# A change to a kernel

A Trainium2 kernel in Tile. Each change is traced through the code before it is run; then its result is given, and at the end why.

## The inputs

From the reference program:

~~~python
D_MODEL = 1024
BATCH = 1
SEQ = 512
DEPTH = 2
DEC_BATCH = 1
DEC_SEQ = 256
PAST_LEN = 128
D_MIX = D_MODEL
N_GROUPS = 4
W_GROUP = D_MIX // N_GROUPS
H_A = 4
NOPE_A = 64
ROPE_A = 32
V_A = W_GROUP // H_A
Q_LORA = 192
KV_LORA = 128
H_B = 4
DK_B = 32
DV_B = W_GROUP // H_B
W_C = W_GROUP
H_C = 4
BW_C = W_C // H_C
CONV_W = 4
CONV_PAD_L = CONV_W // 2
LRU_C = 8.0
H_D = 4
KV_H_D = 2
HD_D = W_GROUP // H_D
GRID_W = 64
ROPE_THETA = 500000.0
ROPE_FRAC = 4
MLA_ROPE_THETA = 10000.0
AXIAL_THETA = 10000.0
Q_BLOCK = 128
EPS = 1e-6
IN_SIZES = (Q_LORA, KV_LORA, ROPE_A, W_GROUP,
            H_B * 2 * DK_B, H_B * 2 * DK_B, H_B * DV_B, W_GROUP,
            W_C, W_GROUP,
            H_D * HD_D, KV_H_D * HD_D, KV_H_D * HD_D, W_GROUP)
N_IN = sum(IN_SIZES)
kernel_name = 'hybrid_hymba_encoder_two_groups'
~~~

The reference program's inputs, by name, type and shape:

~~~text
x_prompt: float32 [1, 512, 1024]
x_sample: float32 [1, 256, 1024]
c_prompt: float32 [1, 1024]
c_sample: float32 [1, 1024]
ada_w: float32 [2, 1024, 3072]
ada_b: float32 [2, 3072]
norm_g: float32 [2, 1024]
w_in: float32 [2, 1024, 2912]
mla_q_norm: float32 [2, 192]
mla_w_uq: float32 [2, 192, 384]
mla_kv_norm: float32 [2, 128]
mla_w_ukv: float32 [2, 128, 512]
diff_lambda: float32 [2, 4, 32]
diff_subln: float32 [2, 64]
lru_conv_w: float32 [2, 4, 256]
lru_conv_b: float32 [2, 256]
lru_wa: float32 [2, 2, 4, 64, 64]
lru_ba: float32 [2, 2, 256]
lru_wx: float32 [2, 2, 4, 64, 64]
lru_bx: float32 [2, 2, 256]
lru_lambda: float32 [2, 2, 256]
gqa_q_norm: float32 [2, 64]
gqa_k_norm: float32 [2, 64]
w_out: float32 [2, 1024, 1024]
final_norm: float32 [1024]
~~~

## The kernel

This version passes the check below. Parts that the changes do not touch are left out, as marked.

~~~python
import math
from contextlib import ExitStack
import numpy as np
import concourse.bass as bass
import concourse.tile as tile
from concourse import mybir
from concourse._compat import with_exitstack
F32 = mybir.dt.float32
F32R = mybir.dt.float32r
I32 = mybir.dt.int32
BF16 = mybir.dt.bfloat16
AF = mybir.ActivationFunctionType
ALU = mybir.AluOpType
AX = mybir.AxisListType
P = 128
D = 1024
KC = 8
T = 768
NT = 6
DEPTH = 2
EPS = 1e-6
GRP = ((0, 512), (512, 256))
GTILES = ((0, 1, 2, 3), (4, 5))
# ... lines 24 to 30 stand in the diff
KORD = (6, 7, 4, 5, 0, 1, 2, 3)
F_D, F_A, F_B, F_C = ((0.897, 1.178), (0.494, 0.213), (1.2, 1.393), (1.833, 0.976))
# ... lines 33 to 40 stand in the diff
KQ, KN, EN_K = ((0, 0), (1, 1), "v")
EN_Z, EN_ZK = ("a", "v")
# ... lines 43 to 52 stand in the diff
for _n, _s in (("qa", 192), ("kva", 128), ("kra", 32), ("ga", 256), ("qb", 256), ("kb", 256),
               ("vb", 256), ("gb", 256), ("xc", 256), ("gc", 256), ("qd", 256), ("kd", 128),
# ... lines 55 to 63 stand in the diff
    dbg = dbg or {}
# ... lines 65 to 85 stand in the diff
        if not box:
            t = sb([P, 2, 256], dt, tag="b")
            box.extend([t[:, 1], t[:, 0]])
        return box.pop()
    def pair(g):
        box = []
        return gt(g, box), gt(g, box)
    def act(out, in_, f=AF.Copy, **kw):
        return nc.scalar.activation(out, in_, f, **kw)
    V = nc.vector
    G = nc.gpsimd
# ... lines 97 to 107 left out
    V.scalar_tensor_tensor(ct_, ct_, 1.0, cT, op0=ALU.add, op1=ALU.mult)
    cs = sb([P, KC, 32])
    G.memset(cs, 0.0)
    V.tensor_scalar(cs[:, :, 0:2], ct_, 0.5, None, op0=ALU.mult)
    sum4 = sb([P, 2])
    nc.sync.dma_start(sum4, I["sum4"])
    PRA = sb([P, DEPTH, PR_N])
    nc.sync.dma_start(PRA, I["PR"])
    ident = sb([P, P])
    nc.sync.dma_start(ident, I["ident"])
# ... lines 118 to 125 stand in the diff
        sh = sb([P, n], I32, tag="rs_s", bufs=3)
        V.tensor_single_scalar(sh, v.bitcast(I32), 1, op=ALU.logical_shift_right)
        y = sb([P, n], tag=tag, bufs=bufs)
        V.tensor_scalar(y.bitcast(I32), sh, -1.0, float(0x5F3759DF), op0=ALU.mult, op1=ALU.add)
        t = sb([P, n], tag="rs_t", bufs=3)
        for _ in range(3):
            V.scalar_tensor_tensor(t, y, -0.5, y, op0=ALU.mult, op1=ALU.mult)
            V.tensor_tensor(t, t, v, op=ALU.mult)
            V.scalar_tensor_tensor(y, t, 1.5, y, op0=ALU.add, op1=ALU.mult)
# ... lines 135 to 138 left out
        V.tensor_single_scalar(sh, u.bitcast(I32), 1, op=ALU.logical_shift_right)
# ... lines 140 to 148 left out
        G.tensor_scalar(v, ss, scale, EPS, op0=ALU.mult, op1=ALU.add)
        return rsqrt(v, n, tag, bufs)
    def copy(e, dst, src):
        if e == "a":
            act(dst, src)
        else:
            V.tensor_copy(dst, src)
    def scaled(e, dst, src, f):
        if e == "a":
            act(dst, src, AF.Copy, scale=f)
        else:
            (G if e == "g" else V).tensor_scalar(dst, src, f, None, op0=ALU.mult)
    turn = {}
    def engine(es):
        turn[es] = i = turn.get(es, -1) + 1
        return {"g": G, "v": V}[es[i % len(es)]]
    def split_w(w, shape, th="wh", tl="wl", eng="g"):
# ... lines 166 to 168 left out
        engine(eng).tensor_tensor(lo, w, hi.bitcast(F32), op=ALU.subtract)
# ... lines 170 to 175 left out
        acc = ps("acc")
# ... lines 177 to 181 left out
    def ada_affine(l, PR, A, B, deep=None):
        for j in (0, 2, 1, 3):
            def evac(acc):
                row = sb([P, 512], tag="tmp")
                V.tensor_copy(row, acc)
                tr = ps("tr")
# ... lines 188 to 206 left out
                b2 = sb([2, 512], tag="t5")
                nc.sync.dma_start(b2, I["adabg"][l, :, c].to_broadcast([2, 512]))
                row = sb([P, 512], tag="tmp")
                V.tensor_copy(row, acc)
                rows = ps("acc")
# ... lines 212 to 219 left out
            w = sb([P, kg, ncol], tag="ws")
# ... lines 221 to 232 left out
    def sumsq(x, ss):
        junk = sb([P, 512], BF16, tag="tmp")
        act(junk[:, :x.shape[1]], x, AF.Square, accum_out=ss)
    def norm_half(x, ss):
        sumsq(x, ss[:, 0:1])
        V.tensor_scalar(ss[:, 0:1], ss[:, 0:1], -1.0 / D, -EPS, op0=ALU.mult, op1=ALU.add)
    def norm_whole(x, ss):
        sumsq(x, ss[:, 1:2])
        V.scalar_tensor_tensor(ss[:, 1:2], ss[:, 1:2], -1.0 / D, ss[:, 0:1], op0=ALU.mult, op1=ALU.add)
        return rsqrt_neg(ss[:, 1:2])
# ... lines 243 to 249 stand in the diff
            act(f[:, :n], tr[:, :n], AF.Identity, scale=A[:, k, g:g + 1], bias=B[:, k, g:g + 1])
            hi, lo = pair(g)
            if EN_M[k % len(EN_M)] == "a":
# ... lines 253 to 255 left out
            engine(EN_ML).tensor_tensor(lo, f[:, :n], hi.bitcast(F32), op=ALU.subtract)
            h[0][k], h[1][k] = hi, lo
    PR = PRA[:, 0]
    A, B = (sb([P, KC, 2], tag="ada" + c, bufs=2) for c in "AB")
# ... lines 260 to 264 left out
    V.tensor_tensor(ab, ab, lam, op=ALU.max)
# ... lines 266 to 268 left out
    V.tensor_scalar(dn, e, 2.0, None, op0=ALU.add)
    V.reciprocal(dn, dn)
    s = sb([P, DEPTH, 4])
    V.tensor_tensor(s, e, dn, op=ALU.mult)
    s2 = sb([P, DEPTH, 4])
    V.tensor_tensor(s2, s, s, op=ALU.mult)
# ... lines 275 to 277 left out
        V.tensor_tensor(pl, pl, s2, op=ALU.mult)
        V.tensor_scalar(pl, pl, 1.0 / k, None, op0=ALU.add)
    V.tensor_tensor(pl, pl, s, op=ALU.mult)
    nm = sb([P, DEPTH, 4])
    V.tensor_scalar(nm, lam, -1.0, 0.0, op0=ALU.mult, op1=ALU.max)
    V.scalar_tensor_tensor(pl, pl, 2.0, nm, op0=ALU.mult, op1=ALU.add)
# ... lines 284 to 298 left out
    for step in START:
# ... lines 300 to 307 left out
        else:
            _, g, hf = step
# ... lines 310 to 313 left out
    for l in range(DEPTH):
        if l:
            PR = PRA[:, l]
        BR = sb([P, BR_N], tag="pt")
        nc.sync.dma_start(BR, I["BR"][l])
        raw = sb([P, 2, 4, 64], tag="rot")
        nc.sync.dma_start(raw, I["rope64"])
        Ct = sb([P, 4, 2, 64], tag="pt")
        St = sb([P, 4, 2, 64], tag="pt")
        for qk in range(2):
            for i, dst in enumerate((Ct, St)):
                g = BR[:, BR_GQ + 128 * qk + 64 * i:BR_GQ + 128 * qk + 64 * (i + 1)]
                engine(EN_C).tensor_tensor(dst[:, :, qk], raw[:, i], g.unsqueeze(1).to_broadcast([P, 4, 64]), op=ALU.mult)
        lam_init = 0.8 - 0.6 * math.exp(-0.3 * l)
        lp = sb([P, 2, 32], tag="lp")
        dl = BR[:, BR_DL:BR_DL + 128].rearrange("p (a b d) -> p a b d", a=2, b=2)
        V.tensor_tensor(lp, dl[:, :, 0], dl[:, :, 1], op=ALU.mult)
        ls = sb([P, 2], tag="ls")
        V.tensor_reduce(ls, lp, axis=AX.X, op=ALU.add)
        act(ls, ls, AF.Exp)
# ... lines 334 to 345 stand in the diff
            return load_split(
                lambda q: I["wt"][l, :, base + q * 2 * ncol:base + (q + 1) * 2 * ncol].rearrange(
                    "p (k c) -> p k c", k=2), 4, 2, ncol, eng=EN_T)
        def token_chunk(ci, evac, loaded=None):
            ncol = TCH[ci][1]
            his, los = loaded or token_load(ci)
            for tt in range(NT):
                acc = ps("acc")
                g = 0 if tt < 4 else 1
                s = slice(tt * P - GRP[g][0], (tt + 1) * P - GRP[g][0])
# ... lines 356 to 364 left out
        def feat_tile(m, evac, loaded=None):
            his, los = loaded or feat_load(m)
            for g, (t0, n) in enumerate(GRP):
                acc = ps("acc")
# ... lines 369 to 371 left out
                evac(g, t0, n, acc)
                yield
        def split_evac(hi, lo, src, scale=None):
            if scale is None:
# ... lines 376 to 379 left out
                V.scalar_tensor_tensor(lo, src, scale, hi.bitcast(F32), op0=ALU.mult, op1=ALU.subtract)
        og = [[None] * KC for _ in range(2)]
# ... lines 382 to 388 stand in the diff
                    t = sb([P, 512], tag="tmp")
# ... lines 390 to 396 stand in the diff
                        V.tensor_tensor(d, d, t[:, :n], op=ALU.mult)
                for i, _ in enumerate(feat_tile(2 + 2 * br + m, evac, w)):
                    if i == 0 and m == 0 and ahead:
                        w = feat_load(2 + 2 * br + 1)
                    yield
                if m == 0 and not ahead:
                    w = feat_load(2 + 2 * br + 1)
        def gate_mul(br, m, g, o, f=ALU.mult):
            n = GRP[g][1]
            k = 2 * br + m
            dump(f"o{l}_{br}_{m}_{g}", o[:, :n])
            if og[g][k] is None:
# ... lines 409 to 420 stand in the diff
                b = ps("s")
                views = [b[:, :256], b[:, 256:]]
            for i in range(2):
                scores(views[i], h2 * 2 + i)
            if n == 512:
                for i in range(2):
                    V.tensor_reduce(mx[:, i:i + 1], views[i], axis=AX.X, op=ALU.min)
            else:
# ... lines 429 to 458 stand in the diff
                e[0] -= 1
            while late and late[0][0] <= 0:
                late.pop(0)[1]()
            pipe.append(job)
# ... lines 463 to 479 stand in the diff
                    pass
# ... lines 481 to 502 stand in the diff
            return both, [[both[h // 2][g][:, :, 64 * (h % 2):64 * (h % 2) + 64] for g in range(2)] for h in range(nh)]
        def v_evac(both, tt, src):
            g, i0 = (0, tt) if tt < 4 else (1, tt - 4)
            for i, vt in enumerate(both):
                copy(EN_V[i % len(EN_V)], vt[g][:, i0], src[:, P * i:P * i + P])
        def transposed(src, g, rows=P):
            tr = ps("tr")
            for i, tt in enumerate(GTILES[g]):
                nc.tensor.transpose(tr[:rows, i * P:(i + 1) * P], src(tt), ident)
            return tr
        def gqa():
            qr = sb([P, NT, 256], tag="rot")
            kr = sb([P, NT, 256], tag="rot")
            ssq = sb([P, NT, 4], tag="ssq")
            ssk = sb([P, NT, 2], tag="ssk")
            both, Vs = v_tiles(2)
            def rope64(dst, z, ss, tt, qk, nh):
                z3 = z.rearrange("p (h d) -> p h d", h=nh)
                zs = z.rearrange("p (h r d) -> p h r d", r=2, d=32)[:, :, ::-1, :]
                sq = sb([P, 256], tag="t1")
# ... lines 523 to 525 left out
                st = St[:, POS[tt], qk].rearrange("p (r d) -> p r d", r=2).unsqueeze(1).to_broadcast([P, nh, 2, 32])
                a = sb([P, 256], tag="t1")
                V.tensor_tensor(a[:, :nh * 64].rearrange("p (h d) -> p h d", h=nh), z3, ct, op=ALU.mult)
                b = sb([P, 256], tag="t1")
# ... lines 530 to 552 left out
                    kn = sb([P, 128], tag="t1")
# ... lines 554 to 567 left out
            st = {}
            for g in GO_D:
                n = GRP[g][1]
                for p in range(2):
                    tr = transposed(lambda tt: kr[:, tt, p * P:(p + 1) * P], g)
                    kh, kl = pair(g)
                    split_evac(kh[:, :n], kl[:, :n], tr[:, :n], -64 ** -0.5)
                    tr = transposed(lambda tt: qr[:, tt, p * P:(p + 1) * P], g)
                    Q = pair(g)
                    for j, q in enumerate(Q):
                        split_evac(q[:64, :n], q[64:, :n], tr[64 * j:64 * j + 64, :n])
                    st[g, p] = kh, kl, Q
            def scores(out, qt, q, kh, kl):
                s = q[:, qt * P:(qt + 1) * P]
                nc.tensor.matmul(out, s, kh, start=True, stop=False)
# ... lines 583 to 595 stand in the diff
            def evac_v(tt, acc):
                v_evac(both, tt, acc)
            yield from token_chunk(2, evac_v)
            qr = sb([P, NT, 256], tag="rot")
            kr = sb([P, NT, 256], tag="rot")
            def mk(dst):
                def evac(tt, acc):
                    copy(EN_Q, dst[:, tt], acc[:, :256])
                    z = dst[:, tt].rearrange("p (s d) -> p s d", s=8)[:, :, 0:8]
                    zs = dst[:, tt].rearrange("p (s r d) -> p s r d", s=8, d=4)[:, :, 0:2, :][:, :, ::-1, :]
                    R = engine(EN_X)
# ... lines 607 to 612 left out
                    R.tensor_tensor(z, a, b, op=ALU.add)
                return evac
            yield from token_chunk(3, mk(qr))
            yield from token_chunk(4, mk(kr))
            def stacks(cp, s, g):
                n = GRP[g][1]
                sl = slice(32 * s, 32 * s + 32)
                q, k = pair(g)
                for i, src in enumerate((cp[0], cp[0], cp[1])):
                    nc.sync.dma_start(q[32 * i:32 * i + 32, :n].bitcast(F32), src[sl, :n].bitcast(F32))
# ... lines 623 to 650 stand in the diff
                    box2 = []
                    os_ = [gt(g, box2, F32) for _ in range(2)]
                    dens = sb([P, n // P, 4], tag="dens", bufs=2)
                    for half in range(2):
                        box = []
                        def cp(half=half, box=box, g=g, n=n):
                            if not box:
                                for src, scale in ((qr, None), (kr, -32 ** -0.5)):
                                    tr = transposed(lambda tt: src[:, tt, half * P:(half + 1) * P], g)
# ... lines 660 to 668 stand in the diff
                ss = ps("tr")
                for m in range(2):
                    sq = sb([P, 512], tag="tmp")
                    act(sq[:, :n], os_[m][:, :n], AF.Square)
                    for i in range(nt):
                        c = i * 4 + 2 * m
                        nc.tensor.matmul(ss[:, c:c + 2], sq[:, i * P:(i + 1) * P], bones, start=True, stop=True)
                v = sb([P, nt * 4], tag="s2")
                d = dens.rearrange("p t h -> p (t h)")
                V.scalar_tensor_tensor(v, d, EPS, d, op0=ALU.mult, op1=ALU.mult)
                V.scalar_tensor_tensor(v, ss[:, :nt * 4], 1.0 / 64, v, op0=ALU.mult, op1=ALU.add)
# ... lines 680 to 698 stand in the diff
            lat = [pair(g) + pair(g) + pair(g) for g in range(2)]
            rq = [None] * NT
            def evac(tt, acc):
                g = 0 if tt < 4 else 1
                qh, ql, (ch, cl) = lat[g][0:4:2], lat[g][1:4:2], lat[g][4:6]
                z = sb([P, 320], tag="pt")
                copy(EN_Z, z, acc[:, :320])
                ss = sb([P, 2], tag="ssa", bufs=2)
                j = sb([P, 256], tag="t1")
# ... lines 708 to 711 left out
                zk = sb([P, 256], tag="t1")
                scaled(EN_ZK, zk[:, :128], z[:, 192:], r[:, 1:2])
                tr = ps("tr")
# ... lines 715 to 732 left out
            qr = [sb([P, NT, 192], tag="rot") for _ in range(2)]
            both, Vs = v_tiles(4)
# ... lines 735 to 738 left out
                    acc = ps("acc")
                    mm3(acc[:, :256], ch[:, s], cl[:, s], wkvh[0][:, 0, 256:], wkvl[0][:, 0, 256:], True, True)
                    v_evac(both, tt, acc)
                    acc = ps("acc")
# ... lines 743 to 759 left out
            def keys(g, p, kp):
                n = GRP[g][1]
                ch, cl = lat[g][4:6]
                acc = ps("tr")
                mm3(acc[:, :n], wkvh[0][:, 0, p * P:(p + 1) * P], wkvl[0][:, 0, p * P:(p + 1) * P], ch, cl, True, True)
                K = []
                for j in range(2):
                    kh, kl = pair(g)
                    split_evac(kh[:64], kl[:64], acc[64 * j:64 * j + 64, :n], -96 ** -0.5)
                    nc.sync.dma_start(kh[64:96].bitcast(F32), kp[:32].bitcast(F32))
                    nc.sync.dma_start(kl[64:96].bitcast(F32), kp[32:64].bitcast(F32))
                    K.append((kh, kl))
                return K
            def scores(out, qt, qh, ql, kh, kl):
                s = slice(qt * P, (qt + 1) * P)
                mm3(out, qh[:96, s], ql[:96, s], kh[:96], kl[:96], True, True)
# ... lines 776 to 784 stand in the diff
                                tr = transposed(lambda tt: kpe[:, tt], g, 32)
                                kp.append(gt(g, []))
                                split_evac(kp[0][:32], kp[0][32:64], tr[:32, :n], -96 ** -0.5)
                            if not K:
                                K.extend(keys(g, p, kp[0]))
                            qh, ql = pair(g)
# ... lines 791 to 799 stand in the diff
            for i in range(2):
                w = sb([P, 4, P], tag="ws")
                nc.sync.dma_start(w, I["wlru"][l, :, 4 * i:4 * i + 4])
                wm.append(split_w(w, [P, 4, P], "pt", "pt"))
            c4, c2, hb = c4s[:, l], c2s[:, l], hbs[:, l]
            hbox = [], []
            for ct in range(2):
                xvs = [gt(g, [], F32) for g in range(2)]
                def evac(g, t0, n, acc):
                    xp = sb([P, n + 3], tag="tmp")
                    G.memset(xp[:, :2], 0.0)
# ... lines 811 to 814 left out
                    V.tensor_scalar(xv, xp[:, :n], cw[:, 0:1], PR[:, PR_CB + ct:PR_CB + ct + 1],
                                    op0=ALU.mult, op1=ALU.add)
                    for j in range(1, 4):
                        V.scalar_tensor_tensor(xv, xp[:, j:j + n], cw[:, j:j + 1], xv, op0=ALU.mult, op1=ALU.add)
                yield from feat_tile(ct, evac)
                mid = []
                for g, (t0, n) in enumerate(GRP):
# ... lines 822 to 824 left out
                    engine(EN_L).tensor_tensor(xl, xv, xh.bitcast(F32), op=ALU.subtract)
                    r_, i_, E = (sb([P, 2, n], tag="p") for _ in range(3))
# ... lines 827 to 833 stand in the diff
                        c = d * 2 + ct
                        act(E[:, d], r_[:, d], AF.Exp, scale=c4[:, c:c + 1], bias=c4[:, c:c + 1])
                        ins = act(r_[:, d], r_[:, d], AF.Tanh, scale=c2[:, c:c + 1], bias=c2[:, c:c + 1])
                    V.scalar_tensor_tensor(r_, E, 1.0, r_, op0=ALU.add, op1=ALU.mult)
                    V.tensor_scalar(E, r_, 1.0, None, op0=ALU.add)
                    V.scalar_tensor_tensor(r_, r_, 2.0, r_, op0=ALU.add, op1=ALU.mult)
                    V.scalar_tensor_tensor(i_, i_, 1.0, xv.unsqueeze(1).to_broadcast([P, 2, n]),
                                           op0=ALU.add, op1=ALU.mult)
                    mid.append((i_, E, r_))
                with tc.issue_after(ins.ins):
                    for _, _, u in mid:
# ... lines 845 to 863 left out
        def w_half(hf, slots):
            for k, (tl, th) in zip(KORD, slots):
                w = sb([P, 512], tag="ws")
                nc.sync.dma_start(w, I["wo"][l, hf, :, k * 512:(k + 1) * 512])
                W[hf, k] = split_w(w, [P, 512], th, tl, EN_W)
                yield
        kpe = sb([P, NT, 32], tag="kpe")
        jobs = {}
        posted = []
        def chain(*gens):
            for g in gens:
                yield from g
        def take(gen, n=10 ** 6):
# ... lines 877 to 902 stand in the diff
            A, B = (sb([P, KC, 2], tag="ada" + c, bufs=2) for c in "AB")
            ada.append(ada_affine(l + 1, PRA[:, l + 1], A, B))
        ada = chain(*ada, ada_gate(l))
        def mixed(brs, ahead):
            for br in brs:
                gen = gates(br, ahead)
                while True:
                    n = 0
                    for _ in range(2):
                        if next(gen, 0) is None:
                            n += 1
                            yield
                    if n == 0:
                        break
# ... lines 917 to 923 stand in the diff
        rot_acc[:] = ROT_B
# ... lines 925 to 930 left out
        rot_acc[:] = ["acc"]
        xsrc = I["x"] if l == 0 else xd
        xs = [[None, None] for _ in range(NT)]
        sst = [None] * NT
        last = l + 1 == DEPTH
# ... lines 936 to 938 left out
        def w_out(g, hf):
            c = slice(hf * 512, (hf + 1) * 512)
            bc = sb([P, 512], tag="b")
# ... lines 942 to 954 left out
                    acc = ps("acc")
# ... lines 956 to 958 left out
                    t = sb([P, 512], tag="tmp")
# ... lines 960 to 986 left out
        def rest():
            while ga not in posted:
                yield
            if last:
                fnt = sb([P, D], tag="p")
                nc.sync.dma_start(fnt, I["fn"])
                fn[:] = fnt[:, :512], fnt[:, 512:]
            yield from split_o(1, ga)
            yield from w_out(ga, 0)
# ... lines 996 to 1003 stand in the diff
        big = [sb([P, 3, 512], F32R, tag="rot") for _ in range(2)]
        take(w_half(1, [("b", "b")] * 2 + [(big[0][:, i], big[1][:, i]) for i in range(3)] + [("pt", "pt")] * 3))
        rot_acc[:] = ROT_C
# ... lines 1007 to 1009 left out
        rot_acc[:] = ["acc"]
        H = Hn
def _rope_tab(half, theta, pos):
    e = (np.arange(half, dtype=np.float32) / np.float32(half)).astype(np.float64)
    inv = np.power(np.float64(theta), -e).astype(np.float32)
# ... lines 1015 to 1019 left out
def _layout(inp):
# ... lines 1021 to 1025 left out
    out["rope8"] = np.stack([_tok(np.concatenate([c, c], 1)), _tok(np.concatenate([-s, s], 1))], 1)
    c, s = _rope_tab(16, 10000.0, pos)
    out["rope32"] = np.stack([_tok(np.concatenate([c, c], 1)), _tok(np.concatenate([-s, s], 1))], 1)
    cr, sr = _rope_tab(16, 10000.0, pos // 64)
    cc, sc = _rope_tab(16, 10000.0, pos % 64)
    out["rope64"] = np.stack([_tok(np.concatenate([cr, cc, cr, cc], 1)),
                              _tok(np.concatenate([-sr, -sc, sr, sc], 1))], 1)
    sum4 = np.zeros((4, 32, 2), np.float32)
    sum4[:, :2] = np.eye(2)
    out["sum4"] = sum4.reshape(P, 2)
    bones = np.zeros((P, 2), np.float32)
# ... lines 1037 to 1046 stand in the diff
    aw = f["ada_w"]
    out["ada"] = aw.reshape(DEPTH, KC, P, 6, 512).transpose(0, 3, 2, 1, 4).reshape(DEPTH, 6, P, KC * 512)
    ab = f["ada_b"]
    out["adabg"] = ab[:, None, 2 * D:]
    PR = np.zeros((DEPTH, P, PR_N), np.float32)
    colT = lambda a: a.reshape(DEPTH, -1, P).transpose(0, 2, 1)
    PR[:, :, PR_NG:PR_NG + 8] = colT(f["norm_g"])
    PR[:, :, PR_SH:PR_SH + 8] = colT(ab[:, :D])
    PR[:, :, PR_SC:PR_SC + 8] = colT(ab[:, D:2 * D])
    PR[:, :, PR_CW:PR_CW + 8] = f["lru_conv_w"].reshape(DEPTH, 4, 2, P).transpose(0, 3, 2, 1).reshape(DEPTH, P, 8)
    PR[:, :, PR_CB:PR_CB + 2] = colT(f["lru_conv_b"])
    for o, n in ((PR_BA, "lru_ba"), (PR_BX, "lru_bx"), (PR_LAM, "lru_lambda")):
# ... lines 1059 to 1064 stand in the diff
    for i, n in enumerate(("gqa_q_norm", "gqa_k_norm")):
        g = f[n][:, _PERM64]
# ... lines 1067 to 1073 stand in the diff
        o, s = OFF[n]
        c = np.arange(o, o + s)
# ... lines 1076 to 1078 left out
    tc_cols = [cols("qd"), np.concatenate([cols("kd"), cols("vd"), cols("kra")]), cols("vb"), cols("qb"), cols("kb"),
               np.concatenate([cols("qa"), cols("kva")])]
    out["wt"] = np.concatenate([w[:, :, c].reshape(DEPTH, KC, P, len(c)).transpose(0, 2, 1, 3).reshape(DEPTH, P, -1)
                                for c in tc_cols], 2)
    fc = np.concatenate([cols(n) for n in ("xc", "ga", "gb", "gc", "gd")])
# ... lines 1084 to 1089 left out
    wl = np.zeros((DEPTH, P, 8, P), np.float32)
    for gi, n in enumerate(("lru_wa", "lru_wx")):
        for d in range(2):
            for h in range(4):
                o = 64 * (h % 2)
                wl[:, o:o + 64, gi * 4 + d * 2 + h // 2, o:o + 64] = f[n][:, d, h]
    out["wlru"] = wl
    wo = f["w_out"]
    out["wo"] = wo.reshape(DEPTH, KC, P, 2, 512).transpose(0, 3, 2, 1, 4).reshape(DEPTH, 2, P, KC * 512)
    out["fn"] = np.repeat(f["final_norm"][None], P, axis=0)
    return {k: np.ascontiguousarray(v) for k, v in out.items()}
def kernel(**inputs):
# ... lines 1102 to 1108 stand in the diff
    with tile.TileContext(nc) as tc:
        body(tc, I, O)
# ... lines 1111 to 1113 left out
~~~

## The check

Each version is built for the chip and then run in the instruction-level simulator with its race detector on. The run must end, and the outputs must be finite and agree with the reference within bounds. A version can fail by a data race, a semaphore race, a deadlock, NaN or inf, wrong values, a read of memory that it has not written, or a refusal by the build. The simulator fills memory that was never written with NaN and refuses most reads of bytes that still belong to an earlier tile. Tile gives a tile its slot at its first write; tiles of one tag take their slots in the order in which the code first writes them, while other ready work may be reordered; a deadlock over slots is found when the kernel is built. The race detector takes semaphore waits and drains, with what follows from them, as order. Queue order serves between TensorE's matmuls and transposes, except in the row-tile case below; on another engine it does not order a compute instruction's write after an earlier compute instruction's read, whatever the distance. It also counts as data races, when nothing orders them, two engines on one PSUM bank and 32-partition quadrant, reads included; two matmuls from different row tiles of one tiling mode into one bank and quadrant; and two Pool instructions in which different Q7 cores both read or both write the same 16 partitions, the cores being counted from each operand's start partition. A wait on an engine's compute instruction covers its earlier compute instructions. Most reads of SBUF or PSUM bytes last written under another tensor's name are refused, padding included.

## Change 1, to the kernel above

~~~diff
--- before.py
+++ after.py
@@ -24,7 +24,7 @@
 POS = (0, 1, 2, 3, 0, 1)
 ROT_A = ["s", "tr", "acc"]
 WO_ORD = ((1, 0), (0, 1), (1, 1))
-ROT_B = ["acc", "tr"]
+ROT_B = ["acc", "tr", "s"]
 START = (("x", 0), ("x", 1), ("w", 0), ("w", 2), ("w", 1), ("w", 3), ("a",), ("a",), ("h", 0, 0), ("a",), ("a",), ("h", 0, 1), ("h", 1, 0), ("h", 1, 1))
 ROT_C = ["s", "tr", "acc"]
 GO_D, GO_A, GO_B = ((0, 1), (0, 1), (0, 1))
@@ -33,8 +33,6 @@
 MIX_A, MIX_B = (((3,), (3,)), ((0, 2, 1), (2, 0, 1)))
 SPL = ((3, 0), (0, 0), (2, 0), None, (3, 1), (0, 1), (2, 1))
 LATE = (3, 4)
-LAG_D, LAG_A, LAG_B = ((1, 1), (1, 1), (1, 2))
-FINE_D, FINE_A, FINE_B = ((1, 1), (1, 1), (0, 1))
 DUE_D, DUE_A, DUE_B = ((0, 0), (0, -3), (0, 2))
 PRE_D, PRE_A, PRE_B, UP_AT = ((0, 0), (0, 0), (0, 0), (5, 5))
 EN_C, EN_N, EN_ML = ("gv", "va", "vvvg")
@@ -43,10 +41,10 @@
 EN_Q = "v"
 EN_X, EN_Y = ("v", "vvg")
 EN_L = "g"
-EN_E, EN_V = ("aav", "a")
+EN_E, EN_V = ("av", "a")
 ADA_T = ("wh", "wl") * 4
 EN_T, EN_F, EN_W, EN_A = ("gvv", "gggv", "ggv", "gv")
-EN_P, EN_D, EN_M = ("va", "vv", "va")
+EN_M = "va"
 TCH = (("qd", 256), ("kdvd", 288), ("vb", 256), ("qb", 256), ("kb", 256), ("a", 320))
 OFF = {}
 _o = 0
@@ -55,9 +53,9 @@
                ("vd", 128), ("gd", 256)):
     OFF[_n] = (_o, _s)
     _o += _s
-PR_NG, PR_SH, PR_SC, PR_CW, PR_CB, PR_BA, PR_BX, PR_LAM, PR_QN, PR_KN, PR_N = (
-    0, 8, 16, 24, 32, 34, 38, 42, 46, 48, 49)
-BR_GQ, BR_DL, BR_SUB, BR_N = 0, 256, 384, 448
+PR_NG, PR_SH, PR_SC, PR_CW, PR_CB, PR_BA, PR_BX, PR_LAM, PR_QN, PR_KN, PR_SUB, PR_N = (
+    0, 8, 16, 24, 32, 34, 38, 42, 46, 48, 49, 50)
+BR_GQ, BR_DL, BR_N = 0, 256, 384
 @with_exitstack
 def body(ctx, tc, I, O, dbg=None):
     nc = tc.nc
@@ -65,21 +63,23 @@
     pool = ctx.enter_context(tc.tile_pool(name="sb", bufs=1))
     ppool = ctx.enter_context(tc.tile_pool(name="ps", bufs=2, space=bass.MemoryType.PSUM))
     dpool = ctx.enter_context(tc.tile_pool(name="dr", bufs=1, space=bass.MemoryType.DRAM))
-    BUFS = {"ws": 4, "wh": 6, "wl": 6, "b": 47, "p": 6, "pt": 6, "rot": 2, "tmp": 2, "t1": 4}
+    BUFS = {"ws": 4, "wh": 6, "wl": 6, "b": 49, "p": 7, "pt": 6, "pt2": 2, "rot": 2, "tmp": 2, "t1": 4}
     cnt = [0]
     def sb(shape, dt=F32, tag=None, bufs=None):
         cnt[0] += 1
         nm = f"{tag or 'c'}_{cnt[0]}"
         tag = tag or nm
         return pool.tile(list(shape), dt, name=nm, tag=tag, bufs=bufs or BUFS.get(tag, 1))
-    PBUFS = {"acc": 2, "s": 2, "tr": 3, "pv": 1}
-    rot_acc = ["acc"]
+    PBUFS = {"acc": 2, "s": 2, "tr": 2, "tr2": 1}
+    rot_acc, rot_mod = ["acc"], ["s", "tr"]
     def ps(tag):
         cnt[0] += 1
-        if tag == "acc":
-            rot_acc.append(rot_acc.pop(0))
-            tag = rot_acc[-1]
-        return ppool.tile([P, 512], F32, name=f"{tag}_{cnt[0]}", tag=tag, bufs=PBUFS[tag])
+        rot = {"acc": rot_acc, "mod": rot_mod}.get(tag)
+        if rot:
+            rot.append(rot.pop(0))
+            tag = rot[-1]
+        shape = [P, 2, 512] if tag == "tr2" else [P, 512]
+        return ppool.tile(shape, F32, name=f"{tag}_{cnt[0]}", tag=tag, bufs=PBUFS[tag])
     def gt(g, box, dt=F32R):
         if g == 0:
             return sb([P, 512], dt, tag="b")
@@ -118,8 +118,6 @@
     c8 = sb([P, 2, 4, 8])
     c32 = sb([P, 2, 4, 32])
     bones = sb([P, 2])
-    Z = sb([P, 512])
-    G.memset(Z, 0.0)
     xd = dpool.tile([T, D], F32, name="xd", tag="xd")
     gd = dpool.tile([2 * DEPTH, D], F32, name="gd", tag="gd")
     def rsqrt(v, n, tag="rs_y", bufs=3):
@@ -243,7 +241,7 @@
     def modulate(g, xns, A, B, h, ks=range(KC)):
         t0, n = GRP[g]
         for k in ks:
-            tr = ps("tr")
+            tr = ps("mod")
             for i, xn in enumerate(xns):
                 nc.tensor.transpose(tr[:, i * P:(i + 1) * P], xn[k // 4][:, (k % 4) * P:(k % 4 + 1) * P], ident)
             f = sb([P, 512], tag="tmp")
@@ -334,12 +332,8 @@
         nlam = sb([P, 1], tag="nlam")
         V.tensor_tensor(nlam, ls[:, 1:2], ls[:, 0:1], op=ALU.subtract)
         V.tensor_scalar(nlam, nlam, -lam_init, None, op0=ALU.add)
-        subS = sb([P, 2, P], tag="subS")
-        nc.sync.dma_start(subS, I["sel4"])
-        s4 = subS.rearrange("p a (b d) -> p a b d", d=64)
-        engine(EN_C).tensor_tensor(s4, s4, BR[:, BR_SUB:BR_SUB + 64].unsqueeze(1).unsqueeze(1).to_broadcast(
-            [P, 2, 2, 64]), op=ALU.mult)
-        engine(EN_C).tensor_scalar(subS, subS, 1.0 - lam_init, None, op0=ALU.mult)
+        subc = sb([P, 1], tag="subc")
+        V.tensor_scalar(subc, PR[:, PR_SUB:PR_SUB + 1], 1.0 - lam_init, None, op0=ALU.mult)
         def token_load(ci):
             ncol = TCH[ci][1]
             base = sum(c for _, c in TCH[:ci]) * KC
@@ -382,7 +376,6 @@
         def gate_in(k, g):
             return og[g][k]
         def gates(br, ahead):
-            boxes = [], []
             w = feat_load(2 + 2 * br)
             for m in range(2):
                 def evac(g, t0, n, acc):
@@ -390,7 +383,7 @@
                     act(t[:, :n], acc[:, :n], AF.Tanh, scale=0.5)
                     d = gate_in(2 * br + m, g)
                     if d is None:
-                        d = og[g][2 * br + m] = gt(g, boxes[g], F32)
+                        d = og[g][2 * br + m] = gt(g, box_of(g, br), F32)
                         V.scalar_tensor_tensor(d, t[:, :n], 1.0, acc[:, :n], op0=ALU.add, op1=ALU.mult)
                     else:
                         V.scalar_tensor_tensor(t[:, :n], t[:, :n], 1.0, acc[:, :n], op0=ALU.add, op1=ALU.mult)
@@ -409,12 +402,10 @@
                 og[g][k] = o
             else:
                 V.tensor_tensor(og[g][k], og[g][k], o[:, :n], op=ALU.mult)
-        def softmax(scores, g, h2, den=None):
+        def softmax(scores, g, h2, den):
             n = GRP[g][1]
             pt = sb([P, 2, n], tag="p")
             mx = sb([P, 2], tag="mx", bufs=4)
-            if den is None:
-                den = sb([P, 2], tag="den", bufs=8)
             if n == 512:
                 views = [ps("s"), ps("s")]
             else:
@@ -429,30 +420,39 @@
                 V.tensor_reduce(mx, b.rearrange("p (a c) -> p a c", a=2), axis=AX.X, op=ALU.min)
             for i in range(2):
                 act(pt[:, i], views[i], AF.Exp, bias=mx[:, i:i + 1], scale=-1.0, accum_out=den[:, i:i + 1])
-            return pt, den
-        def transpose_pv(Ps, g, vt, done):
-            t0, n = GRP[g]
+            return pt
+        def transpose_pv(Ps, g, vts, done):
+            n = GRP[g][1]
             nk = n // P
-            pv = ps("pv")
-            for k0 in range(0, nk, 2):
-                pts = []
-                for kt in (k0, k0 + 1):
-                    tr = ps("tr")
-                    for qt in range(nk):
-                        nc.tensor.transpose(tr[:, qt * P:(qt + 1) * P],
-                                            Ps[qt // 2][:, qt % 2, kt * P:(kt + 1) * P], ident)
-                    pt = sb([P, 512], tag="pt")
-                    copy(EN_E[kt % len(EN_E)], pt[:, :n], tr[:, :n])
-                    pts.append(pt)
-                for i in range(2):
-                    nc.tensor.matmul(pv[64 * i:64 * i + 64, :n], vt[g][:, k0 + i], pts[i][:, :n],
-                                     start=(k0 == 0), stop=(k0 + 2 == nk))
+            pv = ps("tr")
+            step = 512 // n
+            for k0 in range(0, nk, step):
+                kts = range(k0, k0 + step)
+                tr = ps("tr2").rearrange("p a (k c) -> p (a k) c", c=n).rearrange("p (k j) c -> p k j c", j=2)
+                for i, kt in enumerate(kts):
+                    for j in range(2):
+                        for qt in range(nk):
+                            nc.tensor.transpose(tr[:, i, j, qt * P:(qt + 1) * P],
+                                                Ps[j][qt // 2][:, qt % 2, kt * P:(kt + 1) * P], ident)
+                pt = sb([P, step, 2, n], tag="pt2")
+                copy(EN_E[(k0 // step) % len(EN_E)], pt, tr)
                 yield
+                for i, kt in enumerate(kts):
+                    for j in range(2):
+                        nc.tensor.matmul(pv[64 * j:64 * j + 64, :n], vts[j][g][:, kt], pt[:, i, j],
+                                         start=(kt == 0), stop=(kt == nk - 1))
             done(pv)
-        def o_evac(o, j, pv, n):
-            dst = o[64 * j:64 * j + 64, :n]
-            act(dst, pv[64:128, :n])
-            V.tensor_tensor(dst, pv[:64, :n], dst, op=ALU.add)
+        def over_pairs(r, g):
+            nt = GRP[g][1] // P
+            rx = sb([P, nt, 2, 64], tag="rx")
+            G.tensor_copy(rx, r.unsqueeze(3).to_broadcast([P, nt, 2, 64]))
+            bc = ps("tr")
+            for i in range(nt):
+                nc.tensor.transpose(bc[:, i * P:(i + 1) * P], rx[:, i].rearrange("p j d -> p (j d)"), ident)
+            return bc
+        boxes_of = {}
+        def box_of(g, br):
+            return boxes_of.setdefault((g, br), [])
         pipe, late = [], []
         def push(job):
             for e in late:
@@ -463,17 +463,24 @@
             if job:
                 job["stacks"]()
                 job["age"] = 0
-                yield
+                yield 0
+            gens = []
             for j in pipe[::-1]:
                 if j is None:
                     continue
                 if j is not job:
                     j["age"] += 1
                     if j["age"] == j["lag"]:
-                        yield from j["soft"]()
+                        gens.append(j["soft"]())
                     elif j["age"] == j["lag"] + 1:
                         pipe.remove(j)
-                        yield from j["pv"]()
+                        gens.append(j["pv"]())
+            while gens:
+                for gen in list(gens):
+                    if next(gen, 0) == 0:
+                        gens.remove(gen)
+                    else:
+                        yield 1
         def flush():
             while any(pipe):
                 for _ in push(None):
@@ -481,22 +488,35 @@
             pipe.clear()
             while late:
                 late.pop(0)[1]()
-        def plain_job(stacks, scores, vt, j, g, o, after):
+        def plain_job(stacks, scores, vts, g, k):
             n = GRP[g][1]
-            st = {}
+            st = {"qk": {}}
+            def stack(j):
+                st["qk"][j] = stacks(j)
             def soft():
-                st["P"] = []
-                for h2 in range(n // 256):
-                    pt, den = softmax(lambda out, qt: scores(out, qt, *st["qk"]), g, h2)
-                    V.reciprocal(den, den)
-                    for i in range(2):
-                        scaled(EN_P[i], pt[:, i], pt[:, i], den[:, i:i + 1])
-                    st["P"].append(pt)
-                    yield
+                st["P"] = [], []
+                den = st["den"] = sb([P, n // P, 2], tag="den", bufs=4)
+                for j in range(2):
+                    if j == 0:
+                        stack(1)
+                    for h2 in range(n // 256):
+                        st["P"][j].append(softmax(lambda out, qt: scores(out, qt, *st["qk"][j]), g, h2,
+                                                  den[:, 2 * h2:2 * h2 + 2, j]))
+                        yield 1
+                V.reciprocal(den, den)
+            def done(pv):
+                bc = over_pairs(st["den"], g)
+                d = og[g][k]
+                if d is None:
+                    d = og[g][k] = gt(g, box_of(g, k // 2), F32)
+                    act(d[:, :n], bc[:, :n])
+                else:
+                    V.tensor_tensor(d[:, :n], bc[:, :n], d[:, :n], op=ALU.mult)
+                V.tensor_tensor(d[:, :n], pv[:, :n], d[:, :n], op=ALU.mult)
             def pv():
-                yield from transpose_pv(st["P"], g, vt, lambda pv: o_evac(o, j, pv, n))
-                after()
-            return {"stacks": lambda: st.__setitem__("qk", stacks()), "soft": soft, "pv": pv, "w": n // 256}
+                for _ in transpose_pv(st["P"], g, vts, done):
+                    yield 1
+            return {"stacks": lambda: stack(0), "soft": soft, "pv": pv, "w": n // 128}
         def v_tiles(nh):
             boxes = [], []
             both = [[gt(g, boxes[g], F32).rearrange("p (t d) -> p t d", d=P) for g in range(2)] for _ in range(nh // 2)]
@@ -583,13 +603,9 @@
                 nc.tensor.matmul(out, s, kl, start=False, stop=True)
             def attn():
                 for g in GO_D:
-                    box = []
                     for p in range(2):
                         kh, kl, Q = st[g, p]
-                        o = gt(g, box, F32)
-                        for j, q in enumerate(Q):
-                            yield plain_job(lambda q=q, kh=kh, kl=kl: (q, kh, kl), scores, Vs[p], j, g, o,
-                                            lambda g=g, p=p, j=j, o=o: gate_mul(3, p, g, o) if j else None)
+                        yield plain_job(lambda j, Q=Q, kh=kh, kl=kl: (Q[j], kh, kl), scores, [Vs[p]] * 2, g, 6 + p)
             jobs["d"] = attn
         def diff():
             both, Vs = v_tiles(4)
@@ -623,28 +639,37 @@
                 for i, src in enumerate((cp[2], cp[3], cp[2])):
                     nc.sync.dma_start(k[32 * i:32 * i + 32, :n].bitcast(F32), src[sl, :n].bitcast(F32))
                 return q, k
-            def job(g, cp, half, j, o, dens, after):
+            def job(g, cp, half, os_, dens):
                 n = GRP[g][1]
-                st = {}
+                st = {"qk": {}}
+                def stack(j):
+                    st["qk"][j] = [stacks(cp(), 2 * j + i, g) for i in range(2)]
                 def soft():
-                    st["P"] = []
-                    for h2 in range(n // 256):
-                        (p1, d1), (p2, d2) = [softmax(
-                            lambda out, qt: nc.tensor.matmul(out, q[:96, qt * P:(qt + 1) * P], k[:96], start=True,
-                                                             stop=True), g, h2, d) for (q, k), d in
-                            zip(st["qk"], (dens[:, 2 * h2:2 * h2 + 2, 2 * half + j], None))]
-                        V.reciprocal(d2, d2)
-                        V.scalar_tensor_tensor(d2, d2, nlam, d1, op0=ALU.mult, op1=ALU.mult)
-                        for i in range(2):
-                            V.scalar_tensor_tensor(p1[:, i], p2[:, i], d2[:, i:i + 1], p1[:, i],
-                                                   op0=ALU.mult, op1=ALU.add)
-                        st["P"].append(p1)
-                        yield
+                    st["P"] = [], []
+                    for j in range(2):
+                        if j == 0:
+                            stack(1)
+                        for h2 in range(n // 256):
+                            d1, d2 = dens[:, 2 * h2:2 * h2 + 2, 2 * half + j], sb([P, 2], tag="den2", bufs=4)
+                            p1, p2 = [softmax(
+                                lambda out, qt: nc.tensor.matmul(out, q[:96, qt * P:(qt + 1) * P], k[:96], start=True,
+                                                                 stop=True), g, h2, d)
+                                for (q, k), d in zip(st["qk"][j], (d1, d2))]
+                            V.reciprocal(d2, d2)
+                            V.scalar_tensor_tensor(d2, d2, nlam, d1, op0=ALU.mult, op1=ALU.mult)
+                            for i in range(2):
+                                V.scalar_tensor_tensor(p1[:, i], p2[:, i], d2[:, i:i + 1], p1[:, i],
+                                                       op0=ALU.mult, op1=ALU.add)
+                            st["P"][j].append(p1)
+                            yield 1
+                def done(pv):
+                    act(os_[half][:, :n], pv[:, :n])
+                    if half:
+                        post(g, os_, dens)
                 def pv():
-                    yield from transpose_pv(st["P"], g, Vs[2 * half + j], lambda pv: o_evac(o, j, pv, n))
-                    after()
-                return {"stacks": lambda: st.__setitem__("qk", [stacks(cp(), 2 * j + i, g) for i in range(2)]),
-                        "soft": soft, "pv": pv, "w": n // 256}
+                    for _ in transpose_pv(st["P"], g, Vs[2 * half:2 * half + 2], done):
+                        yield 1
+                return {"stacks": lambda: stack(0), "soft": soft, "pv": pv, "w": n // 128}
             def attn():
                 for g in GO_B:
                     n = GRP[g][1]
@@ -660,9 +685,7 @@
                                     box.extend(pair(g))
                                     split_evac(box[-2], box[-1], tr[:, :n], scale)
                             return box
-                        for j in range(2):
-                            yield job(g, cp, half, j, os_[half], dens,
-                                      lambda g=g, os_=os_, dens=dens, last=(half and j): post(g, os_, dens) if last else None)
+                        yield job(g, cp, half, os_, dens)
             def post(g, os_, dens):
                 t0, n = GRP[g]
                 nt = n // P
@@ -680,19 +703,13 @@
                 r = rsqrt(v, nt * 4)
                 late.append([LATE[l], lambda: post2(g, os_, r)])
             def post2(g, os_, r):
-                t0, n = GRP[g]
-                nt = n // P
-                tr = ps("tr")
-                for i in range(nt):
-                    nc.tensor.transpose(tr[:4, i * P:(i + 1) * P], r[:, i * 4:i * 4 + 4], ident)
-                act(Z[:4, :n], tr[:4, :n])
+                n = GRP[g][1]
+                r3 = r.rearrange("p (t h) -> p t h", h=4)
                 for m in range(2):
                     gate_mul(1, m, g, os_[m])
-                for m in range(2):
-                    bc = ps("tr")
-                    nc.tensor.matmul(bc[:, :n], subS[:, m], Z[:, :n], start=True, stop=True)
+                    bc = over_pairs(r3[:, :, 2 * m:2 * m + 2], g)
                     d = og[g][2 + m]
-                    V.tensor_tensor(d[:, :n], bc[:, :n], d[:, :n], op=ALU.mult)
+                    V.scalar_tensor_tensor(d[:, :n], bc[:, :n], subc, d[:, :n], op0=ALU.mult, op1=ALU.mult)
                 posted.append(g)
             jobs["b"] = attn
         def mla(ahead):
@@ -776,9 +793,8 @@
             def attn():
                 for g in GO_A:
                     n = GRP[g][1]
-                    kp, box = [], []
+                    kp = []
                     for p in range(2):
-                        o = gt(g, box, F32)
                         K = []
                         def stacks(j, g=g, p=p, K=K, kp=kp, n=n):
                             if not kp:
@@ -791,9 +807,7 @@
                             tr = transposed(lambda tt: qr[p][:, tt, j * 96:(j + 1) * 96], g, 96)
                             split_evac(qh[:96], ql[:96], tr[:96, :n])
                             return (qh, ql) + K[j]
-                        for j in range(2):
-                            yield plain_job(lambda j=j, f=stacks: f(j), scores, Vs[2 * p + j], j, g, o,
-                                            lambda g=g, p=p, j=j, o=o: gate_mul(0, p, g, o) if j else None)
+                        yield plain_job(stacks, scores, Vs[2 * p:2 * p + 2], g, p)
             jobs["a"] = attn
         def rglru():
             wm = []
@@ -827,7 +841,7 @@
                     for d in range(2):
                         for gi, dst in enumerate((r_, i_)):
                             c = gi * 4 + d * 2 + ct
-                            acc = ps("tr")
+                            acc = ps("acc")
                             wh, wl = wm[gi]
                             mm3(acc[:, :n], wh[:, d * 2 + ct], wl[:, d * 2 + ct], xh, xl, True, True)
                             act(dst[:, d], acc[:, :n], AF.Tanh, bias=hb[:, c:c + 1], scale=0.5)
@@ -877,26 +891,21 @@
             for _ in range(n):
                 if next(gen, 0) == 0:
                     break
-        def weave(js, fill, per, lag, fine, due=0.0):
+        def weave(js, fill, per, lag, due=0.0):
             for j in js:
                 j["lag"] = lag
-                for _ in push(j):
-                    if fine:
-                        due += per * (2 / 5 if j["w"] == 2 else 1 / 3)
+                for step in push(j):
+                    if step:
+                        due += per * 0.5
                         while due >= 1:
                             due -= 1
                             next(fill, None)
-                if not fine:
-                    due += per * j["w"]
-                while due >= 1:
-                    due -= 1
-                    next(fill, None)
         lru, gq = rglru(), gqa()
         rot_acc[:] = ROT_A
         take(gq)
         rot_acc[:] = ["acc"]
         fill = mla(token_load(5) if PRE_D[l] else None)
-        weave(jobs["d"](), fill, F_D[l], LAG_D[l], FINE_D[l], DUE_D[l])
+        weave(jobs["d"](), fill, F_D[l], 1, DUE_D[l])
         take(fill)
         ada = []
         if l + 1 < DEPTH:
@@ -917,7 +926,7 @@
                     if next(ada, 0) is None:
                         yield
         fill = mixed(MIX_A[l], PRE_A[l])
-        weave(jobs["a"](), fill, F_A[l], LAG_A[l], FINE_A[l], DUE_A[l])
+        weave(jobs["a"](), fill, F_A[l], 1, DUE_A[l])
         take(fill)
         flush()
         df = diff()
@@ -996,8 +1005,8 @@
         w0 = w_half(0, [("wl", "wh")] * 4 + [("b", "b")] * 4)
         fill = chain(mixed(MIX_B[l], PRE_B[l]), ada, *[w0 if e is None else split_o(e[0], GO_B[e[1]]) for e in SPL], rest())
         js = list(jobs["b"]())
-        weave(js[:4], fill, F_B[l], LAG_B[l], FINE_B[l], DUE_B[l])
-        weave(js[4:], fill, F_C[l], LAG_B[l], FINE_B[l])
+        weave(js[:2], fill, F_B[l], 1, DUE_B[l])
+        weave(js[2:], fill, F_C[l], 1)
         flush()
         take(fill)
         take(split_o(1, gb))
@@ -1037,10 +1046,6 @@
     bones[:64, 0] = 1
     bones[64:, 1] = 1
     out["bones"] = bones
-    sel4 = np.zeros((P, 2, P), np.float32)
-    for h in range(4):
-        sel4[h, h // 2, 64 * (h % 2):64 * (h % 2) + 64] = 1
-    out["sel4"] = sel4
     out["x"] = np.concatenate([f["x_prompt"][0], f["x_sample"][0]], 0)
     cst = np.concatenate([f["c_prompt"], f["c_sample"]], 0)
     out["cT"] = cst.reshape(2, KC, P).transpose(2, 1, 0)
@@ -1059,6 +1064,7 @@
         PR[:, :, o:o + 4] = colT(f[n].reshape(DEPTH, 512))
     PR[:, :96, PR_QN:PR_QN + 2] = f["mla_q_norm"].reshape(DEPTH, 2, 96).transpose(0, 2, 1)
     PR[:, :, PR_KN] = f["mla_kv_norm"]
+    PR[:, :, PR_SUB] = np.concatenate([f["diff_subln"]] * 2, 1)
     out["PR"] = PR.transpose(1, 0, 2)
     BR = np.zeros((DEPTH, BR_N), np.float32)
     sw = np.concatenate([np.arange(32, 64), np.arange(0, 32)])
@@ -1067,7 +1073,6 @@
         BR[:, BR_GQ + 128 * i:BR_GQ + 128 * i + 64] = g
         BR[:, BR_GQ + 128 * i + 64:BR_GQ + 128 * i + 128] = g[:, sw]
     BR[:, BR_DL:BR_DL + 128] = f["diff_lambda"].reshape(DEPTH, 128)
-    BR[:, BR_SUB:BR_SUB + 64] = f["diff_subln"]
     out["BR"] = np.repeat(BR[:, None], P, axis=1)
     w = f["w_in"]
     def cols(n):
@@ -1102,7 +1107,7 @@
     import concourse.bacc as bacc
     from concourse.bass_utils import run_bass_kernel_spmd
     arrays = _layout(inputs)
-    nc = bacc.Bacc("TRN2", target_bir_lowering=False, num_devices=1)
+    nc = bacc.Bacc("TRN2", target_bir_lowering=False, num_devices=1, dynamic_dma_scratch_size=512)
     I = {n: nc.dram_tensor(n, a.shape, mybir.dt.from_np(a.dtype), kind="ExternalInput").ap()
          for n, a in arrays.items()}
     O = {"y": nc.dram_tensor("y", (T, D), F32, kind="ExternalOutput").ap()}
~~~

### Trace

1. Hunks in diff order.
- `ROT_B` gains "s"; the `LAG_*`, `FINE_*`, `EN_P`, `EN_D` constants go; `EN_E` becomes "av".
- `PR` gains column 49 (`PR_SUB`); `BR` shrinks to 384.
- `BUFS`: "b" 47→49, "p" 6→7, new "pt2" 2. `PBUFS`: "tr" 3→2, "pv" removed, new "tr2" `[P, 2, 512]` ×1; new rotation "mod".
- `Z` and its memset go; `modulate` uses `ps("mod")`.
- `subS` (`[P, 2, P]`) becomes `subc` (`[P, 1]`).
- `gates` takes its box from `box_of`; `softmax` needs `den`.
- `transpose_pv` handles two heads, with `pv = ps("tr")`, "tr2", "pt2"; new `over_pairs` with tag "rx".
- `push` runs generators round-robin; `plain_job` and `job` cover a head pair; "den" `[P, n//P, 2]` ×4, "den2" ×4.
- `post2` uses `over_pairs`; `rglru` gates move from "tr" to "acc"; `weave` is rewritten with lag 1.
- Host: `sel4` goes, `PR_SUB` is filled, `dynamic_dma_scratch_size=512`.

2. PSUM banks. Before: 2+2+3+1 = 8. After: acc 2, s 2, tr 2, tr2 1×2 banks = 8. It fits exactly.

3. "tr2" layout. n=512: step 1, view `[P,1,2,512]`, head j fills bank j in four 128-column transposes. n=256: step 2, `(a k)` has 4 entries, regrouped `[P,2,2,256]`; key tile i is bank i, head j at columns 256j. No transpose crosses a bank. One engine does `copy(..., pt, tr)` over both banks; the Trainium skill, "Advanced Engine Details and Errata", says trn2 reads several banks in one instruction. The next trip's transposes wait for the single slot.

4. PV accumulation. `pv[64*j:64*j+64, :n]`, `start=(kt == 0)`: j=0 writes quadrants 0-1, j=1 quadrants 2-3. The Trainium skill, "PSUM — Partial Sum Buffer", has `first_mm` clear bits only on the quadrants written, so the two groups are independent. Both contract over 128 partitions, one row tile. For n=256, kt=0 starts and kt=1 stops inside one trip. Closed.

5. `over_pairs`. `G.tensor_copy` reads SBUF `den` and writes SBUF `rx`, legal for GpSimd. Transposing `rx[:, i]` (`[q, (j d)]`) puts 1/den of head j on partitions 64j..64j+63, column i·128+q, matching `pv`. In `done`, each VectorE multiply has one PSUM input. All `den[:, 2*h2:2*h2+2, j]` columns are written by `accum_out` before `V.reciprocal(den, den)`. Gate indices: `6 + p` equals 2·3+p, `p` equals 2·0+p. `subc` on partition 64j+d holds `diff_subln[d]` times `1.0 - lam_init`, the factor that `subS` applied. `done` needs `pv` and `bc` together, two "tr" slots of two.

6. SBUF growth per partition: "b" +4096, "p" +4096, "pt2" +8192, "rx" +2048, less `Z` 2048 and `subS` 1024: about +15 KiB. The scratch argument appears to return about 15.5 KiB of the 16 KiB carveout. All visible DMAs are `nc.sync`. The total cannot be formed; this stays a possible refusal.

7. Order of `push` with lag 1. At push of job N, `pipe[::-1]` gives `gens = [soft(N-1), pv(N-2)]`, alternated one yield each. Exhaustion returns 0 and removes the generator; every yield inside is 1.

8. Tag "p" (7 slots, 4096 bytes), plain jobs at n=512. Job N-2 holds 4 P tiles. Every `k0` trip reads all four, so they free only at the k0=3 transposes. Code order: s0, T(0), s1, M(0)T(1), s2, M(1)T(2), s3, M(2)T(3). At s3 the count is 4+4 = 8 against 7. This occurs at the third push of "d" (`soft(1)` with `pv(0)`). Does the eighth tile depend on a cycle? Its Exp waits for T(3). T(3) needs "tr2", freed by copy(2), and copy(2) needs a "pt2" slot freed by M(0). All come earlier in code and none needs s3. T(3) writes another tag and may be reordered ahead, and copy(3) can go before the waiting Exp. The plain case resolves, provided the fill takes no "p" tile and `pv` obtains its "tr" slot.

9. Tag "p", diff jobs at n=512, `js = [g0h0, g0h1, g1h0, g1h1]`. Third push: `soft(g0h1)` with `pv(g0h0)` holding 4. Each round takes p1 and p2 and frees p2. Round 0: peak 6, left 5. Round 1: peak 7, left 6. Round 2: p1 is the 7th, p2 waits for T(3). T(3) needs copy(2), copy(3) then needs M(1). M(0) is the first write of `pv`, so it needs a "tr" slot.

10. First-write order of "tr" in that push. The diff `stack(1)` calls `cp()`, whose box is already filled, so it takes no "tr" tile. `pv(g0h0)` is first written in round 1, before any later "tr" tile. The fill runs with `ROT_B`, so every third accumulator is "tr", "s" or "acc". A fill tile on "s" written after round 2 queues behind the scores of p2: p2's two views hold both "s" slots until their Exp, which waits for T(3). T(3) does not need "s". Fill tiles on "tr" written before round 1 depend only on earlier work. No cycle here.

11. MLA jobs. `push(N)` first runs `stack(0)`: `kp`, `keys` and `transposed` each take a "tr" tile with short life. `soft(N-1)` begins with `stack(1)`, one more "tr" tile, written before `pv`'s M(0). Each evacuation writes new "b" tiles, through `pair(g)` or, for `kp`, `gt(g, [])`. During `pv`, one "tr" slot is held and the fill has `rot_acc = ["acc"]`. `bc` takes the second slot at `done`; it frees after its evacuation into `d`, and `pv` after the multiply. The next push's "tr" tiles follow in order. This holds unless "b" runs dry.

12. Tag "b". `stack(1)` now keeps both heads' stacks alive: diff holds 4 pairs, 8 tiles at g=0, plus the next job's 4 from `stack(0)`, so 12 against 8 before at lag 1. The `o` tiles of plain jobs are gone, saving up to 2, and the pool gains 2. A "b" shortage blocks a "tr" evacuation, and that blocks `pv`, which step 9 needs to free "p". `H`, the V tiles, `og` and `w0` (8 "b" tiles in the fill) share the tag. The lines that fix the full count are left out.

13. `rglru` takes three "p" tiles per group, six live in `mid`. Where `lru` is driven is left out. `flush()` precedes `diff()`, so the left-out lines 925-930 start with no P tiles held. `fnt` takes a "p" tile in `rest()` for the last layer and holds it to the end. By then only n=256 jobs remain: `pv` holds 2, `soft` peaks at 1+2, plus `fnt` gives 6 of 7.

14. `late`. Pushes fall from 8 to 4 with `LATE` (3, 4) unchanged. `post(0)` is queued in the fourth push. `flush` needs two more pushes, then pops the remainder, so both `post2` calls run at the end of `flush`. `rsqrt`'s "rs_y" has 3 bufs and holds two `r` tiles. `rest()` only spins on `yield` until `ga` is posted, and `take(fill)` comes after `flush()`. In `post2`, `og[g][2+m]` is set by `gates(1)` or by `gate_mul` before `d` is read.

15. `box_of` sharing. At g=1 the box for (1, br), with br 0 or 3 for the plain jobs, serves k=2br and 2br+1 exactly once each, whichever of `gates` or `done` comes first: two pops from one tile, each half written whole at n=256 before its read.

16. Removed `Z` memset and `sel4` load: their readers, in the old `post2` and the two `engine(EN_C)` instructions on `subS`, go with them.

17. Weighing. Values, PSUM layout and operand legality close on quoted lines. Two risks remain, neither certain from the printed lines: a slot deadlock through "p" (over-subscribed by one in steps 8 and 9, resolved only by reordering T(3)) combined with "b" and the two "tr" slots, and an SBUF refusal. The riskiest new access is the paired write into `pv`, closed by `pv[64 * j:64 * j + 64, :n]` on disjoint quadrants. The traced slot chains contain no cycle, so the forecast is a pass, with deadlock the likeliest failure.

Verdict before the run: it passes the check (chance of passing: 57 in 100).

### Result

The version deadlocked.

~~~text
DeadlockException: Deadlock detected!
Tile subc_1334_5755 (needed by I-5756, InstTensorScalarPtr from kernel.py::336) is waiting for a slot of tag 'subc' of pool 'sb' (bufs=1); all of that tag's slots are held by subc_171_565.
Tile t5_1056_4575 (needed by I-4576, InstDMACopy from kernel.py::206) is waiting for a slot of tag 't5' of pool 'sb' (bufs=1); all of that tag's slots are held by t5_1009_4375.
Tile tr_935_4055 (needed by I-4056, InstMatmult from kernel.py::187) is waiting for a slot of tag 'tr' of pool 'ps' (bufs=2); all of that tag's slots are held by tr_903_3949, tr_905_3955.
Tile tr2_953_4129 (needed by I-4130, InstMatmult from kernel.py::435) is waiting for a slot of tag 'tr2' of pool 'ps' (bufs=1); all of that tag's slots are held by tr2_923_4017.
Tile b_854_3764 (needed by I-3768, InstDMACopy from kernel.py::640) is waiting for a slot of tag 'b' of pool 'sb' (bufs=49); all of that tag's slots are held by b_104_363, b_105_364, b_108_374, b_109_375, b_112_385, b_113_386, b_116_396, b_117_397, b_126_443, b_127_444, b_130_454, b_131_455, b_134_465, b_135_466, b_138_476, b_139_477, b_142_485, b_145_493, b_148_501, b_151_509, b_154_517, b_157_525, b_160_533, b_163_541, b_413_1671, b_468_1889, b_517_2069, b_610_2444, b_646_2629, b_672_2719, b_696_2838, b_697_2839, b_698_2840, b_734_3098, b_735_3103, b_797_3471, b_834_3700, b_835_3701, b_837_3 [cut]
Tile tmp_986_4279 (needed by I-4280, InstActivation from kernel.py::94) is waiting for a slot of tag 'tmp' of pool 'sb' (bufs=2); all of that tag's slots are held by tmp_934_4053, tmp_975_4219.
Tile acc_1000_4350 (needed by I-4353, InstMatmult from kernel.py::178) is waiting for a slot of tag 'acc' of pool 'ps' (bufs=2); all of that tag's slots are held by acc_985_4254, acc_996_4308.
[cut]
~~~

## Trying a fix

Step 12 named the fault without closing its count. `b_854` waits with 49 of 49 "b" slots held. By the name counter it is likely the first `k` of `stack(1)` for the first diff job, asked for after the second job's four `cp` and four stack tiles. About 36 older tiles and the first job's four `cp` tiles, which this stack must read before they free, fill the rest. The `subc`, "t5", "tr", "tr2", "tmp" and "acc" waits are likely consequences; both lists are cut. A repair must make `stack(1)` of the older diff job before the next job's tiles, so that its `cp` tiles free first. More slots would need at least three times 2 KiB of an uncounted SBUF total.

~~~diff
--- before.py
+++ after.py
@@ -461,4 +461,7 @@
                 late.pop(0)[1]()
             pipe.append(job)
+            for j in pipe:
+                if j and j is not job and "ahead" in j and j["age"] + 1 == j["lag"]:
+                    j["ahead"]()
             if job:
                 job["stacks"]()
@@ -648,6 +651,4 @@
                     st["P"] = [], []
                     for j in range(2):
-                        if j == 0:
-                            stack(1)
                         for h2 in range(n // 256):
                             d1, d2 = dens[:, 2 * h2:2 * h2 + 2, 2 * half + j], sb([P, 2], tag="den2", bufs=4)
@@ -670,5 +671,6 @@
                     for _ in transpose_pv(st["P"], g, Vs[2 * half:2 * half + 2], done):
                         yield 1
-                return {"stacks": lambda: stack(0), "soft": soft, "pv": pv, "w": n // 128}
+                return {"stacks": lambda: stack(0), "ahead": lambda: stack(1), "soft": soft, "pv": pv,
+                        "w": n // 128}
             def attn():
                 for g in GO_B:
~~~

Before the second job's tiles, the count is likely 36 + 4 `cp` + 4 + 4 stack tiles = 48 of 49. The first job's `cp` tiles then free, and its head 0 scores, which need no later "b" tile, free four more for the second job: 48 again. The third push also reaches 48 or 49. The margin is one slot, the base count rests on omitted lines, and "p" at seven slots, the `pv` slot of "tr" or values could still fail. Chance of passing: 66 in 100.

The patched version passed the check.

The run confirms that writing `stack(1)` before the next job's tiles ends the deadlock; the patched version was not run on a chip. It cures the fault for the check by order alone: no slot is added, and every tile and both heads per job stay. It gives up issuing the next diff job's stacks first. The base of about 36 and the one-slot margin rest on left-out lines, and the run does not count them. `plain_job` keeps the old order and passed.

## Why change 1 failed

The rule that decides is Tile's, not a skill page's: tiles of one tag are first written in code order. A tile that waits for a slot holds back every later tile of its tag, and a staging tile frees only after its last reader.

Before the change, one job per head protected these lines, since each job wrote all its stacks when it was pushed. Both heads of one half were stacked before the next half's `cp()`, so the older box had no reader left to be written when the new box was filled. The change paired the heads and put `stack(1)` at the start of `soft`, which `push` reaches only after the next job's `job["stacks"]()`.

On a chip. The build stops while the instructions are being ordered, so no program exists and nothing reaches a chip.

The trace in hindsight. Step 12 found the tag but stopped short: "12 against 8 before at lag 1" counts stacks only. It omits the `cp` boxes, filled by `box.extend(pair(g))` twice per half, 4 tiles each at g=0, both live in the second push. No step ran that push for the diff jobs; steps 9 and 10 begin at the third. Much of the base was countable: `modulate` gives 16+8 tiles and `v_tiles(4)` gives 3.

Step 10 overlooks that the push's own `stack(0)` for g1h0 fills a fresh box and takes two "tr" tiles. Step 10 also says "The fill runs with `ROT_B`", but `rot_acc[:] = ["acc"]` is printed after `rot_acc[:] = ROT_B` and before `weave(js[:2], fill, F_B[l], 1, DUE_B[l])`, and no printed line between changes it again, so the fill's accumulators stay on "acc". Step 13 says that "only n=256 jobs remain" when `fnt` is taken, but by step 14 `ga` is posted at the end of `flush()`, so no attention job remains beside `fnt`. Step 17's "no cycle" rests on traced chains that leave out "b".

The second suspicion, "p" at 8 against 7, has no line in the printed message. The patched version leaves "p" at seven slots and the order of `soft` and `pv` as they were, and it passed.

To carry over. When a change moves a prefetch of the next job ahead of the current job's remaining allocations on a shared pool tag, add up every live tile of that tag at that point, staging tiles included, against `bufs`. Then check whether any holder can free without, directly or through other tags, a tile of that same tag that is first written at or after the waiting one.
